# Direct update of the block inverse in the RWKV chunk solve, and interleaved first three weight units for the retention and up projections

A Trainium2 kernel in raw Bass, reviewed for correctness before it was run.

## The reference

~~~python
import jax, jax.numpy as jnp
from jax import lax
import numpy as np
D_MODEL = 1024
BATCH = 1
SEQ = 512
DEPTH = 2
CHUNK = 64
RET_HEADS = 4
RET_HEAD_DIM = 128
RET_WIDTH = RET_HEADS * RET_HEAD_DIM
RWKV_HEADS = 8
RWKV_HEAD_DIM = 64
RWKV_WIDTH = RWKV_HEADS * RWKV_HEAD_DIM
DECAY_LORA = 64
AAA_LORA = 64
MV_LORA = 32
GATE_LORA = 160
D_FF = 2816
CONV_WIDTH = 3
ROPE_BASE = 10000.0
LN_EPS = 1e-5
RET_NORM_EPS = 1e-6
LNX_EPS = 64e-5
DEEPNORM_ALPHA = (2 * DEPTH) ** 0.25
DEEPNORM_BETA = (8 * DEPTH) ** -0.25
RWKV_SHIFT_WIDTH = 3 * RWKV_WIDTH + DECAY_LORA + AAA_LORA + GATE_LORA
IN_WIDTH = 4 * RET_WIDTH + RWKV_SHIFT_WIDTH + 2 * D_MODEL
kernel_name = 'hybrid_retention_rwkv7_deepnorm'
def _split(t, sizes):
    out, o = [], 0
    for s in sizes:
        out.append(t[..., o:o + s])
        o += s
    return out
def _layer_norm(x, g, b):
    xf = x.astype(jnp.float32)
    xc = xf - jnp.mean(xf, -1, keepdims=True)
    var = jnp.mean(xc * xc, -1, keepdims=True)
    return xc * lax.rsqrt(var + LN_EPS) * g.astype(jnp.float32) + b.astype(jnp.float32)
def _token_shift(z, mu):
    z_prev = jnp.pad(z[:, :-1], ((0, 0), (1, 0), (0, 0)))
    return z + mu * (z_prev - z)
def _rotary(t, pos):
    half = t.shape[-1] // 2
    inv_freq = ROPE_BASE ** (-jnp.arange(half, dtype=jnp.float32) / half)
    ang = pos[:, None] * inv_freq[None, :]
    cos = jnp.cos(ang)[None, :, None, :]
    sin = jnp.sin(ang)[None, :, None, :]
    t1, t2 = t[..., :half], t[..., half:]
    return jnp.concatenate([t1 * cos - t2 * sin, t1 * sin + t2 * cos], -1)
def _retention_core(q, k, v):
    B, S, H, Dh = q.shape
    N = S // CHUNK
    log_g = jnp.log(1.0 - 2.0 ** (-5.0 - jnp.arange(H, dtype=jnp.float32)))
    idx = jnp.arange(CHUNK, dtype=jnp.float32)
    intra_decay = jnp.exp(log_g[:, None, None] * jnp.abs(idx[:, None] - idx[None, :]))
    q_decay = jnp.exp(log_g[None, :] * (idx[:, None] + 1.0))
    k_decay = jnp.exp(log_g[None, :] * (CHUNK - 1.0 - idx[:, None]))
    chunk_decay = jnp.exp(log_g * CHUNK)
    qc = q.reshape(B, N, CHUNK, H, Dh)
    kc = k.reshape(B, N, CHUNK, H, Dh)
    vc = v.reshape(B, N, CHUNK, H, Dh)
    scores = jnp.einsum('bnchd,bnshd->bnhcs', qc, kc) * intra_decay
    intra = jnp.einsum('bnhcs,bnshd->bnchd', scores, vc)
    def step(R, inp):
        qi, ki, vi = inp
        cross = jnp.einsum('bchd,bhde->bche', qi, R) * q_decay[None, :, :, None]
        R = R * chunk_decay[None, :, None, None] + jnp.einsum(
            'bchd,bche->bhde', ki * k_decay[None, :, :, None], vi)
        return R, cross
    R0 = jnp.zeros((B, H, Dh, Dh), jnp.float32)
    xs = (jnp.moveaxis(qc, 1, 0), jnp.moveaxis(kc, 1, 0), jnp.moveaxis(vc, 1, 0))
    _, cross = lax.scan(step, R0, xs)
    cross = jnp.moveaxis(cross, 0, 1)
    return (intra + cross).reshape(B, S, H, Dh)
def _retention_branch(q, k, v, g, pos, w_o):
    B, S, _ = q.shape
    shp = (B, S, RET_HEADS, RET_HEAD_DIM)
    qh = _rotary(q.astype(jnp.float32).reshape(shp), pos)
    kh = _rotary(k.astype(jnp.float32).reshape(shp), pos) * RET_HEAD_DIM ** -0.5
    vh = v.astype(jnp.float32).reshape(shp)
    o = _retention_core(qh, kh, vh)
    o = o * lax.rsqrt(jnp.mean(o * o, -1, keepdims=True) + RET_NORM_EPS)
    o = o.reshape(B, S, RET_WIDTH) * jax.nn.silu(g.astype(jnp.float32))
    return o.astype(q.dtype) @ w_o
def _rwkv7_recurrence(r, w, k, v, a, b):
    B, S, H, N = r.shape
    def step(state, inp):
        r_t, w_t, k_t, v_t, a_t, b_t = inp
        sa = jnp.einsum('bhij,bhj->bhi', state, a_t)
        state = (state * w_t[:, :, None, :] + sa[..., None] * b_t[:, :, None, :]
                 + v_t[..., None] * k_t[:, :, None, :])
        y = jnp.einsum('bhij,bhj->bhi', state, r_t)
        return state, y
    xs = tuple(jnp.moveaxis(t, 1, 0) for t in (r, w, k, v, a, b))
    _, y = lax.scan(step, jnp.zeros((B, H, N, N), jnp.float32), xs)
    return jnp.moveaxis(y, 0, 1)
def _rwkv7_branch(z, v_first, vres, w0, w2, a0, a2, g2, k_k, k_a, r_k, lnx_g, lnx_b, w_o):
    B, S, _ = z.shape
    f32 = jnp.float32
    r, k, v, wl, al, gl = _split(z, [RWKV_WIDTH] * 3 + [DECAY_LORA, AAA_LORA, GATE_LORA])
    w_log = -jax.nn.softplus(-(w0 + jnp.tanh(wl) @ w2)) - 0.5
    decay = jnp.exp(-jnp.exp(w_log.astype(f32)))
    a = jax.nn.sigmoid(a0 + al @ a2)
    if vres is None:
        v_first = v
    else:
        vl, v0, v2 = vres
        v = v + (v_first - v) * jax.nn.sigmoid(v0 + vl @ v2)
    g = jax.nn.sigmoid(gl) @ g2
    def heads(t):
        return t.astype(f32).reshape(B, S, RWKV_HEADS, RWKV_HEAD_DIM)
    kk = heads(k * k_k)
    kk = kk / jnp.maximum(jnp.sqrt(jnp.sum(kk * kk, -1, keepdims=True)), 1e-12)
    k = k * (1.0 + (a - 1.0) * k_a)
    rh, kh, vh, ah = heads(r), heads(k), heads(v), heads(a)
    y = _rwkv7_recurrence(rh, heads(decay), kh, vh, -kk, kk * ah)
    yc = y - jnp.mean(y, -1, keepdims=True)
    yn = yc * lax.rsqrt(jnp.mean(yc * yc, -1, keepdims=True) + LNX_EPS)
    yn = yn.reshape(B, S, RWKV_WIDTH) * lnx_g + lnx_b
    bonus = jnp.sum(rh * kh * r_k, -1, keepdims=True) * vh
    y = yn + bonus.reshape(B, S, RWKV_WIDTH)
    return (y * g).astype(z.dtype) @ w_o, v_first
def _causal_dwconv(z, w, b):
    S = z.shape[1]
    zp = jnp.pad(z, ((0, 0), (CONV_WIDTH - 1, 0), (0, 0)))
    out = zp[:, 0:S] * w[0]
    for j in range(1, CONV_WIDTH):
        out = out + zp[:, j:j + S] * w[j]
    return out + b
def setup_inputs(seed: int = 0) -> dict:
    key = jax.random.key(seed)
    ks = iter(jax.random.split(key, 40))
    f32 = jnp.float32
    L, D = DEPTH, D_MODEL
    beta = DEEPNORM_BETA
    def nrm(shape, scale):
        return jax.random.normal(next(ks), shape, f32) * scale
    x = nrm((BATCH, SEQ, D), 1.0)
    col_scale = np.ones((IN_WIDTH,), np.float32)
    col_scale[2 * RET_WIDTH:3 * RET_WIDTH] = beta
    rv = 4 * RET_WIDTH + 2 * RWKV_WIDTH
    col_scale[rv:rv + RWKV_WIDTH] = beta
    w_in = nrm((L, D, IN_WIDTH), D ** -0.5) * jnp.asarray(col_scale)
    mu_shift = jax.random.uniform(next(ks), (L, RWKV_SHIFT_WIDTH), f32)
    w_vres_in = nrm((L - 1, D, MV_LORA), D ** -0.5)
    mu_vres = jax.random.uniform(next(ks), (L - 1, MV_LORA), f32)
    v0 = 1.0 + nrm((L - 1, RWKV_WIDTH), 0.1)
    v2 = nrm((L - 1, MV_LORA, RWKV_WIDTH), MV_LORA ** -0.5)
    w0 = jax.random.uniform(next(ks), (L, RWKV_WIDTH), f32, -3.0, 0.0)
    w2 = nrm((L, DECAY_LORA, RWKV_WIDTH), 0.5 * DECAY_LORA ** -0.5)
    a0 = nrm((L, RWKV_WIDTH), 0.1)
    a2 = nrm((L, AAA_LORA, RWKV_WIDTH), AAA_LORA ** -0.5)
    g2 = nrm((L, GATE_LORA, RWKV_WIDTH), GATE_LORA ** -0.5)
    k_k = 0.85 + nrm((L, RWKV_WIDTH), 0.05)
    k_a = 1.0 + nrm((L, RWKV_WIDTH), 0.05)
    r_k = nrm((L, RWKV_HEADS, RWKV_HEAD_DIM), 0.1)
    lnx_g = 1.0 + nrm((L, RWKV_WIDTH), 0.05)
    lnx_b = nrm((L, RWKV_WIDTH), 0.02)
    w_ret_o = nrm((L, RET_WIDTH, D), RET_WIDTH ** -0.5 * beta)
    w_rwkv_o = nrm((L, RWKV_WIDTH, D), RWKV_WIDTH ** -0.5 * beta)
    w_out = nrm((L, D, D), D ** -0.5 * beta)
    ln1_g = 1.0 + nrm((L, D), 0.05)
    ln1_b = nrm((L, D), 0.02)
    w_up = nrm((L, D, 2 * D_FF), D ** -0.5)
    conv_w = nrm((L, CONV_WIDTH, D_FF), CONV_WIDTH ** -0.5)
    conv_b = nrm((L, D_FF), 0.02)
    w_down = nrm((L, D_FF, D), D_FF ** -0.5 * beta)
    ln2_g = 1.0 + nrm((L, D), 0.05)
    ln2_b = nrm((L, D), 0.02)
    return {'x': x, 'w_in': w_in, 'mu_shift': mu_shift, 'w_vres_in': w_vres_in,
            'mu_vres': mu_vres, 'v0': v0, 'v2': v2, 'w0': w0, 'w2': w2, 'a0': a0,
            'a2': a2, 'g2': g2, 'k_k': k_k, 'k_a': k_a, 'r_k': r_k, 'lnx_g': lnx_g,
            'lnx_b': lnx_b, 'w_ret_o': w_ret_o, 'w_rwkv_o': w_rwkv_o, 'w_out': w_out,
            'ln1_g': ln1_g, 'ln1_b': ln1_b, 'w_up': w_up, 'conv_w': conv_w,
            'conv_b': conv_b, 'w_down': w_down, 'ln2_g': ln2_g, 'ln2_b': ln2_b}
def reference(x, w_in, mu_shift, w_vres_in, mu_vres, v0, v2, w0, w2, a0, a2, g2, k_k, k_a,
              r_k, lnx_g, lnx_b, w_ret_o, w_rwkv_o, w_out, ln1_g, ln1_b, w_up, conv_w,
              conv_b, w_down, ln2_g, ln2_b):
    dtype = x.dtype
    S = x.shape[1]
    pos = jnp.arange(S, dtype=jnp.float32)
    v_first = None
    for l in range(DEPTH):
        if l == 0:
            h = x @ w_in[0]
            vres_in = None
        else:
            h = x @ jnp.concatenate([w_in[l], w_vres_in[l - 1]], axis=1)
        q, k, v, g_ret, rw, gate_a, gate_b = _split(
            h, [RET_WIDTH] * 4 + [RWKV_SHIFT_WIDTH, D_MODEL, D_MODEL])
        if l > 0:
            vl = _token_shift(h[..., IN_WIDTH:], mu_vres[l - 1])
            vres_in = (vl, v0[l - 1], v2[l - 1])
        ret_out = _retention_branch(q, k, v, g_ret, pos, w_ret_o[l])
        rwkv_out, v_first = _rwkv7_branch(
            _token_shift(rw, mu_shift[l]), v_first, vres_in, w0[l], w2[l], a0[l], a2[l],
            g2[l], k_k[l], k_a[l], r_k[l], lnx_g[l], lnx_b[l], w_rwkv_o[l])
        mixed = jax.nn.sigmoid(gate_a) * ret_out + jax.nn.sigmoid(gate_b) * rwkv_out
        x = _layer_norm(DEEPNORM_ALPHA * x + mixed @ w_out[l], ln1_g[l], ln1_b[l]).astype(dtype)
        up = x @ w_up[l]
        gate = _causal_dwconv(up[..., :D_FF], conv_w[l], conv_b[l])
        ffn = (jax.nn.silu(gate) * up[..., D_FF:]) @ w_down[l]
        x = _layer_norm(DEEPNORM_ALPHA * x + ffn, ln2_g[l], ln2_b[l]).astype(dtype)
    return x
_drawn_inputs = setup_inputs
def setup_inputs(seed=0):
    import zlib
    import numpy as np
    out = dict(_drawn_inputs(seed))
    spreads = {}
    factors = {'w_vres_in': 4.002,
     'mu_vres': 8.0,
     'v0': 33.599,
     'v2': 3.998,
     'w2': 8.0,
     'a0': 8.0,
     'k_k': 37.069,
     'k_a': 8.0,
     'r_k': 7.391,
     'lnx_g': 8.0,
     'lnx_b': 32.353,
     'conv_b': 8.0}
    for name, (base, spread) in spreads.items():
        noise = np.random.default_rng([zlib.crc32(name.encode()), seed]).standard_normal(out[name].shape)
        drawn = base * np.exp(spread * noise) if base else spread * noise
        out[name] = __import__('jax').numpy.asarray(drawn.astype(out[name].dtype))
    for name, factor in factors.items():
        out[name] = (out[name] * factor).astype(out[name].dtype)
    return out
~~~

## The kernel before

This version passed the check below.

Parts that the change does not touch are left out, as marked.

~~~python
from contextlib import ExitStack
import concourse.bass as bass
from concourse import mybir
F32 = mybir.dt.float32
F32R = mybir.dt.float32r
ACT = mybir.ActivationFunctionType
ALU = mybir.AluOpType
P = 128
LAYERS = 2
D = 1024
T = 512
KT = D // P
CH = 64
NCH = T // CH
RH = 4
RW_TILES = 4
FF = 2816
FT = FF // P
RING = 3
ALPHA = (2 * LAYERS) ** 0.25
LN_EPS, RET_EPS, LNX_EPS = 1e-5, 1e-6, 64e-5
LOG_DECAY = 0.6065306597126334
U_RET, U_RETV, U_LORA, U_RKV, U_GA, U_GB, U_OUT, U_UP, U_DOWN = 0, 12, 16, 19, 31, 43, 55, 63, 107
UNITS = 129
ALL_UNITS = LAYERS * UNITS
# ... lines 26 to 28 left out
NPAR = 2216
K_ID, K_ONE, K_BLK, K_MASK, K_LEV, K_SCAN, K_EPS = 0, 128, 256, 384, 512, 896, 1408
NCONST = 1416
# ... lines 32 to 52 left out
def build(nc, x_d, w_d, par_d, const_d, tab_d, out_d):
    with ExitStack() as ctx:
# ... lines 55 to 57 left out
        KB = 1024
# ... lines 59 to 71 left out
        R = o
# ... lines 73 to 131 left out
        ps = ctx.enter_context(nc.psum_tensor("ps", [P, 8, 512], F32))
        def sem(name):
            return ctx.enter_context(nc.semaphore(name))
# ... lines 135 to 180 left out
        HALF = (slice(0, T // 2), slice(T // 2, T))
        Z_BANK, T_BANK = (4, 0), (3, 1)
        O_BANKS = ((0, 3), (4, 5))
        C2 = CH // 2
        def quarter(ap, row, col):
            return ap[row:row + C2].rearrange("q (h t) -> q h t", t=CH)[:, :, col:col + C2]
        block = ctx.enter_context(nc.Block())
# ... lines 188 to 208 left out
        def _(pool):
            def low(s, n, first=False):
                pool.wait_ge(hi_ready, n + 1)
                if not first:
                    pool.wait_ge(unit_done, n - 1)
                nc.gpsimd.tensor_tensor(lo[s][:, :], raw[s][:, :], hi[s][:, :], ALU.subtract).then_inc(lo_ready, 1)
            for s in range(RING):
                low(s, s, True)
# ... lines 217 to 222 left out
        def _(a):
            A = nc.scalar.activation
            def split_x(j, src):
                A(xh[:, j, :], src, ACT.Copy).then_inc(x_hi, 1)
            def split(s, n, turn):
                a.wait_ge(raw_loaded[s], 16 * turn + 16)
                A(hi[s][:, :], raw[s][:, :], ACT.Copy).then_inc(hi_ready, 1)
            split(0, 0, 0)
            for j in range(KT):
# ... lines 232 to 238 left out
            with a.Fori(0, LAYERS) as l:
                u0 = l * UNITS
                t0 = l * (UNITS // RING)
                def unit(k, i=None, each=0):
                    m = k + RING
                    n, turn = u0 + m, t0 + m // RING
                    if i is not None:
                        n, turn = n + i * each, turn + i * (each // RING)
                    a.wait_ge(unit_done, n - 1)
                    split(m % RING, n, turn)
                def gated_wait(s, v):
                    a.wait_ge(s, v)
                    a.sem_inc(gate_ac, 1)
                a.wait_ge(x_split, 16 * l + 8)
                a.dma_start(par[:, :], par_d[bass.ds(l, 1)].rearrange("a p n -> (a p) n")).then_inc(par_loaded, 16)
                for i in range(2):
                    a.dma_start(tab[i][:, :], tab_d[i]).then_inc(tab_loaded[i], 16)
                with a.Fori(0, RH) as h:
                    for part in range(2):
                        unit(U_RET + part, h, 3)
                        scale = 1.0 if part == 0 else float(P) ** -0.5
                        a.wait_ge(ret_in, 12 * l + 3 * h + part + 1)
                        A(tmp[part][0:64, :], ps[64:128, part, :], ACT.Copy, scale=scale)
                        A(tmp[part][64:128, :], ps[0:64, part, :], ACT.Copy, scale=scale).then_inc(ret_evac, 1)
                    unit(U_RET + 2, h, 3)
                    a.wait_ge(ret_in, 12 * l + 3 * h + 3)
                    A(tmp[2][:, :], ps[:, 2, :], ACT.Sigmoid).then_inc(ret_evac, 1)
                a.wait_ge(ret_in, 12 * l + 15)
                for i in range(2):
                    a.dma_start(tab[i][:, :], tab_d[2 + i]).then_inc(tab_loaded[i], 16)
                for k in range(4):
                    unit(U_RETV + k)
                for t in range(4):
                    A(vn[:, t, :], ps[:, 3 + t, :], ACT.Copy).then_inc(v_nat, 1)
                a.wait_ge(cleared, 4 * l + 4)
                a.wait_ge(const_loaded, 16)
                for k in range(3):
                    unit(U_LORA + k)
                    A(zl[:, k, 1:T + 1], ps[:, (U_LORA + k) % RING, :], ACT.Copy).then_inc(z_evac, 1)
                a.wait_ge(z_shifted, 15 * l + 3)
                A(zl[0:64, 0, 1:T + 1], zl[0:64, 0, 1:T + 1], ACT.Tanh).then_inc(lora_act, 1)
                A(zl[:, 1, 1:T + 1], zl[:, 1, 1:T + 1], ACT.Sigmoid).then_inc(lora_act, 1)
                A(zl[0:32, 2, 1:T + 1], zl[0:32, 2, 1:T + 1], ACT.Sigmoid).then_inc(lora_act, 1)
                for p in range(RW_TILES):
                    for k, z in enumerate((zr, zk, zv)):
# ... lines 284 to 292 left out
                        first = CH if z is zv else 1
                        A(z[:, p, first:first + T], ps[:, (U_RKV + k) % RING, :], ACT.Copy).then_inc(z_evac, 1)
                        if k == 2:
                            a.wait_ge(o_sum, 4 * l + p + 1)
# ... lines 297 to 305 left out
                for p in range(4):
                    a.wait_ge(kk_raw, 4 * l + p + 1)
                    a.wait_ge(scanned, 4 * l + p + 1)
                    A(bon[:, p, :], kn[:, p, :], ACT.Square).then_inc(kk_sq, 1)
                for h in range(RH):
                    a.wait_ge(o_norm, 4 * l + h + 1)
                    A(oh[:, h, :], o_ret[:, h, :], ACT.Copy).then_inc(o_hi, 1)
                for p in range(4):
                    a.wait_ge(v_mixed, 4 * l + p + 1)
# ... lines 315 to 317 left out
                for p in range(4):
                    a.wait_ge(kk_sum, 4 * l + p + 1)
                    A(bon[:, p, :], ps[:, 4 + p, :], ACT.Sqrt).then_inc(kk_root, 1)
                with a.Fori(0, 4) as m:
                    for k in range(2):
                        unit(U_GA + k, m, 3)
# ... lines 324 to 326 left out
                def stage(c, b):
                    a.sem_inc(gate_ac, 1)
                    for dst, z, off in (
                            (vc[:, :, CH:2 * CH], zv, CH), (bkc[:, :, 0, :], ka_, 0), (bkc[:, :, 1, :], zk, 1),
                            (arc[b][:, :, 0, :], kn, 0), (arc[b][:, :, 1, :], zr, 1)):
                        if isinstance(c, int):
                            src = z[:, :, off + c * CH:off + (c + 1) * CH]
                        else:
                            src = z[:, :, bass.ds(c * CH + off, CH)]
                        A(dst, src, ACT.Copy).then_inc(chunk_in, 1)
                def by_token(k, b):
                    for i, dst in enumerate((vz[b], bkn[b])):
                        a.wait_ge(tr_done, 2 * (8 * l + k) + i + 1)
                        A(dst[:, :], ps[:, (5, 2)[i], :], ACT.Copy).then_inc(tr_evac, 1)
                def z1_copy(k, level):
                    for half in range(2):
                        a.wait_ge(z1_done, 12 * (8 * l + k) + 2 * level + half + 1)
                        dst, src = z1[:, HALF[half]], ps[0:CH, Z_BANK[half], HALF[half]]
                        if level == 5:
                            dst, src = quarter(dst, C2, 0), quarter(src, C2, 0)
                        A(dst, src, ACT.Copy).then_inc(z1_ready, 1)
                def x_copy(k, level):
                    for half in range(2):
                        a.wait_ge(t_done, 8 * (8 * l + k) + 2 * level - 1 + half)
                        A(xx[:, HALF[half]], ps[0:CH, T_BANK[half], HALF[half]], ACT.Copy).then_inc(xx_ready, 1)
                def rhs_copy(k):
                    a.wait_ge(rhs_done, 8 * l + k + 1)
                    A(rhs[0:CH, :], ps[CH:P, 4, :], ACT.Copy).then_inc(rhs_ready, 1)
                def y_copy(c, k):
                    gated_wait(y_done, 8 * l + k + 1)
                    if isinstance(c, int):
                        dst = zr[:, :, 1 + c * CH:1 + (c + 1) * CH]
                    else:
                        dst = zr[:, :, bass.ds(c * CH + 1, CH)]
                    A(dst, ps[:, 6, 0:4 * CH].rearrange("q (p t) -> q p t", p=4), ACT.Copy).then_inc(y_evac, 1)
                a.wait_ge(scaled, 4 * l + 4)
                stage(0, 0)
                by_token(0, 0)
                for level in range(1, 6):
                    z1_copy(0, level)
                    if level < 4:
                        x_copy(0, level)
                def chunk(c, b, k, last=False):
                    if not last:
                        a.wait_ge(tr_done, 2 * (8 * l + k) + 2)
                        if not (isinstance(k, int) and k == 0):
                            a.wait_ge(y_done, 8 * l + k)
                            a.wait_ge(vrow_ready, 8 * l + k)
                        stage(c + 1, 1 - b)
                    rhs_copy(k)
                    if not last:
                        by_token(k + 1, 1 - b)
                    y_copy(c, k)
                    if not last:
                        for level in range(1, 6):
                            z1_copy(k + 1, level)
                            if level < 4:
                                x_copy(k + 1, level)
                chunk(0, 0, 0)
                with a.Fori(0, 3) as i:
                    chunk(2 * i + 1, 1, 2 * i + 1)
                    chunk(2 * i + 2, 0, 2 * i + 2)
                chunk(7, 1, 7, True)
                for p in range(4):
                    a.wait_ge(g_done, 4 * l + p + 1)
                    A(kn[:, p, :], ps[:, p % 2, :], ACT.Copy).then_inc(g_evac, 1)
                for p in range(4):
                    a.wait_ge(y_cent, 4 * l + p + 1)
                    A(tmp[p][:, :], zr[:, p, 1:T + 1], ACT.Square).then_inc(y_sq, 1)
                for g in range(KT):
                    unit(U_GB + g)
                    A(gb[:, g, :], ps[:, 1 + g % 2, :], ACT.Sigmoid).then_inc(mix_act, 1)
                    if g == 0:
                        for p in range(4):
                            a.wait_ge(y_var, 4 * l + p + 1)
                            A(tmp[p][:, :], ps[:, 4 + p, :], ACT.Sqrt, scale=1.0 / CH,
                              bias=cst[:, K_EPS + 2:K_EPS + 3]).then_inc(y_root, 1)
                    if 3 <= g <= 6:
                        a.wait_ge(y_out, 4 * l + g - 2)
                        A(yh[:, g - 3, :], zr[:, g - 3, 1:T + 1], ACT.Copy).then_inc(y_hi, 1)
                for m in range(4):
                    unit(U_GB + KT + m)
                    for k in range(2):
                        a.wait_ge(mix_sum, 8 * l + 2 * m + k + 3)
                        A(mh[:, 2 * m + k, :], tmp[k][:, :], ACT.Copy).then_inc(mix_hi, 1)
                def norm(n, beta):
                    for j in range(KT):
# ... lines 414 to 428 left out
                def ff_pair(b, u, j, i=None):
# ... lines 430 to 443 left out
                    dst = ah[:, j, :] if isinstance(j, int) else ah[:, bass.ds(j, 1), :].rearrange("q a t -> q (a t)")
                    A(dst, fa[:, :], ACT.Copy).then_inc(ff_hi, 1)
                with a.Fori(0, 7) as i:
                    for k in range(3):
# ... lines 448 to 468 left out
        def _(v):
            V = nc.vector
# ... lines 471 to 479 left out
            for j in range(KT):
                v.wait_ge(x_hi, j + 1)
                V.tensor_tensor(xl[:, j, :], x_sum[:, j, :], xh[:, j, :], ALU.subtract).then_inc(x_split, 1)
            with v.Fori(0, LAYERS) as l:
                step.layer(l)
                u0 = l * UNITS
                for i in range(2):
                    v.wait_ge(tab_loaded[i], 48 * l + 16)
                v.wait_ge(x_split, 16 * l + 8)
                v.sem_inc(gate_dve, 1)
                with v.Fori(0, RH) as h:
                    step.enter(h, 4)
                    for part in range(2):
# ... lines 493 to 497 left out
                        settle()
                        V.tensor_tensor(dst, dst, tmp[part][:, :], ALU.add).then_inc(ret_in, 1)
                    dst = gs[:, bass.ds(h, 1), :].rearrange("q a t -> q (a t)")
                    v.wait_ge(ret_evac, 12 * l + 3 * h + 3)
                    V.tensor_tensor(dst, ps[:, 2, :], tmp[2][:, :], ALU.mult).then_inc(ret_in, 1)
                    step.leave(RH)
                V.memset(zr[:, :, 0:1], 0.0).then_inc(cleared, 1)
# ... lines 505 to 600 left out
                with v.Fori(0, 4) as m:
# ... lines 602 to 629 left out
                    for k in range(2):
                        v.wait_ge(gate_act, 8 * l + 2 * m + k + 3)
                        v.wait_ge(unit_done, u0 + U_GA + 3 * m + 4)
                        src = ps[:, (0, 3)[k], :]
                        V.tensor_tensor(ma_tile(m, k), src, tmp[k][:, :], ALU.mult).then_inc(gate_mul, 1)
                    v.wait_ge(bon_sum, 4 * l + m + 1)
                    V.tensor_tensor(bm, ps[:, 5, :], tile(zv, m, CH), ALU.mult).then_inc(bon_done, 1)
# ... lines 637 to 649 left out
                def lt(k, b, level):
                    n = 8 * l + k
                    src = am[b][0:CH, :, :, 0:CH].rearrange("q a h t -> q (a h) t")
                    if level:
                        v.wait_ge(z1_done, 12 * n + 2 * level)
                    dst, mask_ = ltm[0:CH, :].rearrange("q (h t) -> q h t", h=8), level_mask(b, level)
                    if level == 5:
                        dst, src, mask_ = (z[0:C2, :, C2:CH] for z in (dst, src, mask_))
                    V.tensor_tensor(dst, src, mask_, ALU.mult).then_inc(lt_ready, 1)
                def masked(k, b):
                    for par_ in range(2):
# ... lines 661 to 663 left out
                    v.wait_ge(a_masked, 2 * (8 * l + k) + 2)
                def grow(k, b, level):
                    c8 = 8 * l + k
                    h4 = (lambda ap: ap.rearrange("q (h t) -> q h t", h=4))
                    if level == 0:
                        v.wait_ge(lt_ready, 6 * c8 + 1)
                        for half in HALF:
                            V.tensor_tensor(h4(xt[b][:, half]), h4(ltm[0:CH, half]), over(ident64, 4), ALU.add)\
                                .then_inc(xt_ready, 1)
                        for half in range(2):
                            v.wait_ge(z1_done, 12 * c8 + half + 1)
                            V.tensor_tensor(h4(xx[:, HALF[half]]), h4(ps[0:CH, Z_BANK[half], HALF[half]]),
                                            over(ident64, 4), ALU.add).then_inc(xx_ready, 1)
                        v.wait_ge(xt_ready, 12 * c8 + 2)
                        lt(k, b, 1)
                        return
                    if level < 5:
                        lt(k, b, level + 1)
                    if level == 4:
                        for half in range(2):
                            v.wait_ge(t_done, 8 * c8 + 2 * level - 1 + half)
                            dst = quarter(xx[:, HALF[half]], 0, 0)
                            src = quarter(ps[0:CH, T_BANK[half], HALF[half]], 0, 0)
                            V.tensor_tensor(dst, src, dst, ALU.add).then_inc(xx_ready, 1)
                    for half in range(2):
                        v.wait_ge(tt_done, 10 * c8 + 2 * level - 1 + half)
                        dst, src = xt[b][:, HALF[half]], ps[CH:P, T_BANK[half], HALF[half]]
                        if level == 5:
                            dst, src = quarter(dst, 0, C2), quarter(src, 0, C2)
                        V.tensor_tensor(dst, src, dst, ALU.add).then_inc(xt_ready, 1)
                def v_rows(k, b):
                    V.tensor_copy(uv[CH:P, :], vz[b][CH:P, :]).then_inc(vrow_ready, 1)
                def u_copy(k):
                    v.wait_ge(u_done, 8 * l + k + 1)
                    V.tensor_copy(uv[0:CH, :], ps[0:CH, 5, :]).then_inc(u_ready, 1)
                def state(c, k):
                    v.wait_ge(h_done, 8 * l + k + 1)
                    v.wait_ge(y_done, 8 * l + k + 1)
                    do(V.tensor_tensor(ht[:, :, :], ps[:, 7, 0:4 * CH].rearrange("q (p i) -> q p i", p=4),
                                       hc[:, :, :], ALU.add))
                    settle()
# ... lines 705 to 709 left out
                    for half in range(2):
                        r = slice(half * CH, half * CH + CH)
                        do(V.tensor_tensor(hbd[r, :, r], ht[r], scale[r], ALU.mult))
                    V.tensor_tensor(hc[:, :, :], ht[:, :, :], scale, ALU.mult).then_inc(h_ready, 1)
# ... lines 714 to 765 left out
                for m in range(4):
                    v.wait_ge(unit_done, u0 + U_GB + KT + m + 2)
                    if m:
                        v.wait_ge(mix_split, 8 * l + 2 * m + 2)
# ... lines 770 to 798 left out
                def norm(n, gamma, beta):
# ... lines 800 to 814 left out
                    def low(j):
                        v.wait_ge(x_hi, 8 * n + j + 9)
                        V.scalar_tensor_tensor(out=xl[:, j, :], in0=x_sum[:, j, :],
                                               scalar=par[:, beta + j:beta + j + 1], in1=xh[:, j, :],
                                               op0=ALU.add, op1=ALU.subtract).then_inc(x_split, 1)
                    for j in range(KT):
                        V.scalar_tensor_tensor(out=x_sum[:, j, :], in0=x_sum[:, j, :],
# ... lines 822 to 829 left out
                for j in range(KT):
                    v.wait_ge(unit_done, u0 + U_OUT + j + 2)
                    residual(j, (j + 6) % 8)
                norm(2 * l, C_L1G, C_L1B)
                v.wait_ge(x_split, 16 * l + 16)
                do(V.memset(cg[0][:, 0:2], 0.0))
                settle()
                def ff_pair(b, u, j, i=None):
# ... lines 838 to 852 left out
                    up = u0 + u + 3 if i is None else u0 + u + 3 + 6 * i
                    v.wait_ge(unit_done, up)
                    V.tensor_tensor(fa[:, :], ps[:, (u + 1) % RING, :], cc[b][:, :], ALU.mult).then_inc(ff_prod, 1)
                    v.wait_ge(ff_hi, n + 1)
# ... lines 857 to 868 left out
                for j in range(KT):
                    if j < KT - 1:
                        v.wait_ge(down_done, 7 * l + j + 1)
                    else:
                        v.wait_ge(unit_done, u0 + UNITS + 1)
                    residual(j, j)
                norm(2 * l + 1, C_L2G, C_L2B)
                step.end()
            v.wait_ge(x_split, 16 * LAYERS + 8)
            for j in range(4, KT):
                V.tensor_tensor(x_sum[:, j, :], xh[:, j, :].bitcast(F32), xl[:, j, :].bitcast(F32), ALU.add)\
                    .then_inc(x_whole, 1)
        @block.tensor
        def _(pe):
            MM = nc.tensor.matmul
            def split_product(out, w, x, k, start, stop, last=None):
                (wh, wl), (xh_, xl_) = w, x
                MM(out, wh, xh_, start=start, stop=False)
                MM(out, wl, xh_, start=False, stop=False)
                ins = MM(out, wh, xl_, start=False, stop=stop)
                if last is not None:
                    ins.then_inc(last, 1)
            pe.sem_inc(unit_done, 1)
            with pe.Fori(0, LAYERS) as l:
                u0 = l * UNITS
                def unit_ready(k, i=None, each=0):
                    n = u0 + k + 1
                    pe.wait_ge(lo_ready, n if i is None else n + i * each)
                def dense(k, bank, i=None, each=0, x=None, x_steps=None, x_ready=x_split):
                    unit_ready(k, i, each)
                    s = k % RING
                    for t in range(KT):
                        if x_steps is not None:
                            pe.wait_ge(x_ready, x_steps + t + 1)
                        w = [z[:, t * P:(t + 1) * P] for z in (hi[s], lo[s])]
                        split_product(ps[:, bank, :], w, [z[:, t, :] for z in (x or (xh, xl))], t, t == 0,
                                      t == KT - 1, unit_done if t == KT - 1 else None)
                def half_dense(k, i, each, x, banks):
                    unit_ready(k, i, each)
                    s = k % RING
                    for n in range(2):
                        for t in range(4):
                            w = [z[:, (4 * n + t) * P:(4 * n + t + 1) * P] for z in (hi[s], lo[s])]
                            split_product(ps[:, banks[n], :], w, [z[:, t, :] for z in x], t, t == 0, t == 3,
                                          unit_done if n == 1 and t == 3 else None)
                with pe.Fori(0, RH) as h:
                    for k in range(3):
                        pe.wait_ge(ret_in, 12 * l + 3 * h + k + 1)
                        dense(U_RET + k, k, h, 3, x_steps=16 * l if k == 0 else None)
                for k in range(4):
                    unit_ready(U_RETV + k)
                    s = (U_RETV + k) % RING
                    for t in range(4):
                        for kk in range(2):
                            kt = 2 * k + kk
                            last = t == 3 and kk == 1
                            tok = slice(t * P, (t + 1) * P)
                            wc = slice(kk * 512, kk * 512 + 512)
                            out = ps[:, 3 + t, :]
                            MM(out, xh[:, kt, tok], hi[s][:, wc], start=kt == 0, stop=False)
                            MM(out, xh[:, kt, tok], lo[s][:, wc], start=False, stop=False)
                            ins = MM(out, xl[:, kt, tok], hi[s][:, wc], start=False, stop=kt == KT - 1)
                            if last:
                                ins.then_inc(unit_done, 1)
                pe.wait_ge(const_loaded, 16)
                pe.wait_ge(ret_in, 12 * l + 15)
                for k in range(3):
                    dense(U_LORA + k, (U_LORA + k) % RING)
                def scores(n):
                    h, s = n // 4, n % 4
                    if n < 2:
                        pe.wait_ge(v_nat, 4 * l + 4)
                    else:
                        pe.wait_ge(sc_ready, 16 * l + n - 1)
                    MM(ps[:, 3 + n % 2, 0:T - P * s], qk[:, RH + h, s * P:(s + 1) * P], qk[:, h, s * P:T],
                       start=True, stop=True).then_inc(st_done, 1)
                def output(n):
                    h, s = n // 4, n % 4
                    pe.wait_ge(sc_ready, 16 * l + n + 1)
                    if s == 0 and h:
                        pe.wait_ge(o_sq, 4 * l + h)
                    MM(ps[:, 5, s * P:T], vn[:, s, h * P:(h + 1) * P], tmp[n % 2][:, 0:T - P * s],
# ... lines 951 to 998 left out
                def products(k, b):
                    n = 8 * l + k
                    for i in range(2):
                        pe.wait_ge(chunk_in, 5 * n + (1, 3)[i])
                        for p in range(4):
                            src = bkc[:, p, :, :].rearrange("q a t -> q (a t)") if i else vc[:, p, :]
                            ins = nc.tensor.transpose(ps[:, (5, 2)[i], p * P:(p + 1) * P], src, ident)
                        ins.then_inc(tr_done, 1)
                    if not (isinstance(k, int) and k == 0):
                        pe.wait_ge(xt_ready, 12 * n)
                    pe.wait_ge(chunk_in, 5 * n + 5)
                    for par_ in range(2):
                        r = slice(par_ * CH, par_ * CH + CH)
                        for p in range(4):
                            ins = MM(ps[:, par_, p * P:(p + 1) * P], bkc[r, p, :, :].rearrange("q a t -> q (a t)"),
                                     arc[b][r, p, :, :].rearrange("q a t -> q (a t)"), start=True, stop=True)
                        ins.then_inc(a_done, 1)
                def wait64(s, value):
                    pe.wait_ge(s, value)
                    pe.sem_inc(gate_pe, 1)
                H8 = [(h % 2) * 4 + h // 2 for h in range(8)]
                def z1_mm(k, b, level):
                    n = 8 * l + k
                    wait64(lt_ready, 6 * n + level + 1)
                    for half in range(2):
                        if level:
                            wait64(xx_ready, 10 * n + 2 * level - 1 + half)
                        for h in range(4 * half, 4 * half + 4):
                            c = slice(h * CH, (h + 1) * CH)
                            out = ps[0:CH, Z_BANK[half], c]
                            if level == 0:
                                ins = nc.tensor.transpose(out, ltm[0:CH, c], ident64)
                            elif level == 5:
                                w, x = slice(h * CH + C2, (h + 1) * CH), slice(h * CH, h * CH + C2)
                                ins = MM(ps[C2:CH, Z_BANK[half], x], ltm[0:C2, w], xx[0:C2, x], start=True, stop=True)
                            else:
                                ins = MM(out, ltm[0:CH, c], xx[:, c], start=True, stop=True)
                        ins.then_inc(z1_done, 1)
                def t_mm(k, b, level):
                    n = 8 * l + k
                    for half in range(2):
                        pe.wait_ge(xt_ready, 12 * n + 2 * level - 1 + half)
                        wait64(z1_ready, 10 * n + 2 * level - 1 + half)
                        if level == 4:
                            for h in range(4 * half, 4 * half + 4):
                                r, c = slice(0, C2), slice(h * CH, h * CH + C2)
                                ins = MM(ps[r, T_BANK[half], c], xt[b][r, c], z1[r, c], start=True, stop=True)
                            ins.then_inc(t_done, 1)
                    for half in range(2):
                        for h in range(4 * half, 4 * half + 4):
                            r, c, t = slice(0, CH), slice(h * CH, (h + 1) * CH), slice(h * CH, (h + 1) * CH)
                            out = ps[CH:P, T_BANK[half], c]
                            if level == 5:
                                r, c, t = slice(C2, CH), slice(h * CH, h * CH + C2), slice(h * CH + C2, (h + 1) * CH)
                                out = ps[CH:CH + C2, T_BANK[half], t]
                            ins = MM(out, z1[r, c], xt[b][r, t], start=True, stop=True)
                        ins.then_inc(tt_done, 1)
                    if level < 4:
                        for half in range(2):
                            wait64(xt_ready, 12 * n + 2 * level + 1 + half)
                            for h in range(4 * half, 4 * half + 4):
                                c = slice(h * CH, (h + 1) * CH)
                                ins = nc.tensor.transpose(ps[0:CH, T_BANK[half], c], xt[b][:, c], ident64)
                            ins.then_inc(t_done, 1)
                def am_of(b, h):
                    return am[b][:, h % 2, h // 2, :]
                def col(h):
                    return slice(H8[h] * CH, (H8[h] + 1) * CH)
                def s1(k, b):
                    n = 8 * l + k
                    first = isinstance(k, int) and k == 0
                    if not first:
                        pe.wait_ge(h_ready, n)
                        pe.wait_ge(y_evac, n)
                        pe.wait_ge(rhs_ready, n)
                    pe.wait_ge(a_masked, 2 * n + 2)
                    pe.wait_ge(tr_evac, 2 * n + 2)
                    for h in range(8):
                        MM(ps[CH:P, 4, col(h)], arc[b][:, h // 2, 0, :], hbd[:, h // 2, (h % 2) * CH:(h % 2) * CH + CH],
                           start=True, stop=False)
                        ins = MM(ps[CH:P, 4, col(h)], am_of(b, h)[:, 0:CH], vz[b][:, h * CH:(h + 1) * CH],
                                 start=False, stop=True)
                    ins.then_inc(rhs_done, 1)
                def s2(k, b, last):
                    n = 8 * l + k
                    if not last:
                        pe.wait_ge(tr_evac, 2 * n + 3)
                    pe.wait_ge(xt_ready, 12 * n + 12)
                    wait64(rhs_ready, n + 1)
                    for h in range(8):
                        ins = MM(ps[0:CH, 5, h * CH:(h + 1) * CH], xt[b][:, col(h)], rhs[0:CH, col(h)], start=True,
                                 stop=True)
                    ins.then_inc(u_done, 1)
                def s34(k, b):
# ... lines 1093 to 1095 left out
                    for h in range(8):
                        c = slice(h * CH, (h + 1) * CH)
                        r = slice((h % 2) * CH, (h % 2) * CH + CH)
                        ins = MM(ps[r, 7, (h // 2) * CH:(h // 2 + 1) * CH], bkn[b][:, c], uv[:, c], start=True,
                                 stop=True)
# ... lines 1101 to 1149 left out
                for g in range(KT):
                    pe.wait_ge(mix_act, 8 * l + g + 1)
                    if g == 1:
                        pe.wait_ge(y_cent, 4 * l + 4)
                    dense(U_GB + g, 1 + g % 2)
                    if g == 0:
                        for p in range(4):
# ... lines 1157 to 1162 left out
                    if m >= 2:
                        pe.wait_ge(mix_sum, 8 * l + 2 * m)
                    half_dense(U_GB + KT + m, None, 0, (yh, yl), O_BANKS[m % 2])
                for j in range(KT):
                    dense(U_OUT + j, (j + 6) % 8, x=(mh, ml), x_steps=8 * l + 2 if j == 0 else None,
                          x_ready=mix_split)
                def norm(n):
                    pe.wait_ge(ln_acc, n + 1)
                    MM(ps[:, 4, :], ones, tmp[0][:, :], start=True, stop=True).then_inc(ln_mean, 1)
                    for i in range(4):
                        pe.wait_ge(ln_pair, 4 * n + i + 1)
                        MM(ps[:, 5, :], ones, tmp[2 * i % 4][:, :], start=i == 0, stop=i == 3).then_inc(ln_var, 1)
                norm(2 * l)
                def bank_free(k, i):
                    if k % 2:
                        pe.wait_ge(ff_gate, 22 * l + 3 * i + k // 2 + 2)
                    else:
                        pe.wait_ge(ff_prod, 22 * l + 3 * i + k // 2 + 1)
                with pe.Fori(0, 7) as i:
                    for k in range(6):
                        bank_free(k, i)
                        dense(U_UP + k, (U_UP + k) % RING, i, 6, x_steps=16 * l + 8 if k == 0 else None)
                for k in range(2):
                    bank_free(k, 7)
                    dense(U_UP + 42 + k, k)
                def down(u, k, start, stop, i=None):
                    unit_ready(u, i, 3)
                    s = u % RING
                    pick = (lambda z: z[:, k, :] if isinstance(k, int)
                            else z[:, bass.ds(k, 1), :].rearrange("q a t -> q (a t)"))
                    for n in (*range(2, 8), 0, 1):
                        if start and n == 0:
                            pe.wait_ge(ff_prod, 22 * l + 24)
                        w = [z[:, n * P:(n + 1) * P] for z in (hi[s], lo[s])]
                        split_product(ps[:, n, :], w, (pick(ah), pick(al)), None, start, stop,
                                      unit_done if n == 1 else None)
                pe.wait_ge(ff_split, 22 * l + 22)
                down(U_DOWN, 0, True, False)
                pe.sem_inc(gate_pe, 1)
                with pe.Fori(0, 6) as i:
                    for k in range(3):
                        down(U_DOWN + 1 + k, 3 * i + k + 1, False, False, i)
                pe.wait_ge(ff_split, 22 * l + 23)
                for n, k in [(n, k) for k in range(3) for n in range(4)] + [(n, k) for n in range(4, 8)
                                                                          for k in range(3)]:
                    u = U_DOWN + 19 + k
                    if n == 0:
                        unit_ready(u)
                    w = [z[:, n * P:(n + 1) * P] for z in (hi[u % RING], lo[u % RING])]
                    done = unit_done if n == 7 else down_done if k == 2 else None
                    split_product(ps[:, n, :], w, (ah[:, 19 + k, :], al[:, 19 + k, :]), None, False, k == 2, done)
                norm(2 * l + 1)
def _layout(inputs):
    import numpy as np
    f = {k: np.asarray(v) for k, v in inputs.items()}
    zero = np.float32(0)
# ... lines 1219 to 1313 left out
def kernel(**inputs):
# ... lines 1315 to 1322 left out
    args = [nc.dram_tensor(n, a.shape, F32, kind="ExternalInput").ap() for n, a in arrays.items()]
    args.append(nc.dram_tensor("out_t", (D, T), F32, kind="ExternalOutput").ap())
# ... lines 1325 to 1328 left out
~~~

## The change

The chunk solve keeps an inverse `xx` and its transpose `xt`. Levels 1 to 3 now compute the update of `xx` directly as `xt^T @ z1` and add it on the Vector engine, as level 4 already did, in place of transposing the finished `xt` and copying it on the Scalar engine. This takes a PE, ACT and DVE round trip out of each of levels 1 to 3. At the two places where the PE waits for the layer norm to deliver `x` tile by tile, `ramp` runs three weight units side by side in three banks, so that each of the first four arriving tiles feeds three times as many matmuls.

~~~diff
--- before.py
+++ after.py
@@ -344,12 +344,8 @@
                         dst, src = z1[:, HALF[half]], ps[0:CH, Z_BANK[half], HALF[half]]
                         if level == 5:
                             dst, src = quarter(dst, C2, 0), quarter(src, C2, 0)
                         A(dst, src, ACT.Copy).then_inc(z1_ready, 1)
-                def x_copy(k, level):
-                    for half in range(2):
-                        a.wait_ge(t_done, 8 * (8 * l + k) + 2 * level - 1 + half)
-                        A(xx[:, HALF[half]], ps[0:CH, T_BANK[half], HALF[half]], ACT.Copy).then_inc(xx_ready, 1)
                 def rhs_copy(k):
                     a.wait_ge(rhs_done, 8 * l + k + 1)
                     A(rhs[0:CH, :], ps[CH:P, 4, :], ACT.Copy).then_inc(rhs_ready, 1)
                 def y_copy(c, k):
@@ -363,10 +359,8 @@
                 stage(0, 0)
                 by_token(0, 0)
                 for level in range(1, 6):
                     z1_copy(0, level)
-                    if level < 4:
-                        x_copy(0, level)
                 def chunk(c, b, k, last=False):
                     if not last:
                         a.wait_ge(tr_done, 2 * (8 * l + k) + 2)
                         if not (isinstance(k, int) and k == 0):
@@ -379,10 +373,8 @@
                     y_copy(c, k)
                     if not last:
                         for level in range(1, 6):
                             z1_copy(k + 1, level)
-                            if level < 4:
-                                x_copy(k + 1, level)
                 chunk(0, 0, 0)
                 with a.Fori(0, 3) as i:
                     chunk(2 * i + 1, 1, 2 * i + 1)
                     chunk(2 * i + 2, 0, 2 * i + 2)
@@ -678,13 +670,13 @@
                         lt(k, b, 1)
                         return
                     if level < 5:
                         lt(k, b, level + 1)
-                    if level == 4:
                         for half in range(2):
                             v.wait_ge(t_done, 8 * c8 + 2 * level - 1 + half)
-                            dst = quarter(xx[:, HALF[half]], 0, 0)
-                            src = quarter(ps[0:CH, T_BANK[half], HALF[half]], 0, 0)
+                            dst, src = xx[:, HALF[half]], ps[0:CH, T_BANK[half], HALF[half]]
+                            if level == 4:
+                                dst, src = quarter(dst, 0, 0), quarter(src, 0, 0)
                             V.tensor_tensor(dst, src, dst, ALU.add).then_inc(xx_ready, 1)
                     for half in range(2):
                         v.wait_ge(tt_done, 10 * c8 + 2 * level - 1 + half)
                         dst, src = xt[b][:, HALF[half]], ps[CH:P, T_BANK[half], HALF[half]]
@@ -902,20 +894,35 @@
                             pe.wait_ge(x_ready, x_steps + t + 1)
                         w = [z[:, t * P:(t + 1) * P] for z in (hi[s], lo[s])]
                         split_product(ps[:, bank, :], w, [z[:, t, :] for z in (x or (xh, xl))], t, t == 0,
                                       t == KT - 1, unit_done if t == KT - 1 else None)
+                def ramp(k, banks, x_steps):
+                    for s in range(RING):
+                        unit_ready(k + s)
+                    steps = [(t, s) for t in range(4) for s in range(RING)]
+                    steps += [(t, s) for s in range(RING) for t in range(4, KT)]
+                    for n, (t, s) in enumerate(steps):
+                        if n < 16 and s == 0:
+                            pe.wait_ge(x_split, x_steps + t + 1)
+                        slot = (k + s) % RING
+                        w = [z[:, t * P:(t + 1) * P] for z in (hi[slot], lo[slot])]
+                        split_product(ps[:, banks[s], :], w, (xh[:, t, :], xl[:, t, :]), t, t == 0, t == KT - 1,
+                                      unit_done if t == KT - 1 else None)
                 def half_dense(k, i, each, x, banks):
                     unit_ready(k, i, each)
                     s = k % RING
                     for n in range(2):
                         for t in range(4):
                             w = [z[:, (4 * n + t) * P:(4 * n + t + 1) * P] for z in (hi[s], lo[s])]
                             split_product(ps[:, banks[n], :], w, [z[:, t, :] for z in x], t, t == 0, t == 3,
                                           unit_done if n == 1 and t == 3 else None)
-                with pe.Fori(0, RH) as h:
+                pe.wait_ge(ret_in, 12 * l + 3)
+                ramp(U_RET, (0, 1, 2), 16 * l)
+                pe.sem_inc(gate_pe, 1)
+                with pe.Fori(1, RH) as h:
                     for k in range(3):
                         pe.wait_ge(ret_in, 12 * l + 3 * h + k + 1)
-                        dense(U_RET + k, k, h, 3, x_steps=16 * l if k == 0 else None)
+                        dense(U_RET + k, k, h, 3)
                 for k in range(4):
                     unit_ready(U_RETV + k)
                     s = (U_RETV + k) % RING
                     for t in range(4):
@@ -1038,29 +1045,26 @@
                     n = 8 * l + k
                     for half in range(2):
                         pe.wait_ge(xt_ready, 12 * n + 2 * level - 1 + half)
                         wait64(z1_ready, 10 * n + 2 * level - 1 + half)
-                        if level == 4:
+                        if level < 5:
                             for h in range(4 * half, 4 * half + 4):
-                                r, c = slice(0, C2), slice(h * CH, h * CH + C2)
+                                r, c = slice(0, CH), slice(h * CH, (h + 1) * CH)
+                                if level == 4:
+                                    r, c = slice(0, C2), slice(h * CH, h * CH + C2)
                                 ins = MM(ps[r, T_BANK[half], c], xt[b][r, c], z1[r, c], start=True, stop=True)
                             ins.then_inc(t_done, 1)
                     for half in range(2):
                         for h in range(4 * half, 4 * half + 4):
-                            r, c, t = slice(0, CH), slice(h * CH, (h + 1) * CH), slice(h * CH, (h + 1) * CH)
+                            c, r = slice(h * CH, (h + 1) * CH), slice(0, CH)
                             out = ps[CH:P, T_BANK[half], c]
                             if level == 5:
-                                r, c, t = slice(C2, CH), slice(h * CH, h * CH + C2), slice(h * CH + C2, (h + 1) * CH)
-                                out = ps[CH:CH + C2, T_BANK[half], t]
-                            ins = MM(out, z1[r, c], xt[b][r, t], start=True, stop=True)
+                                c, r = slice(h * CH, h * CH + C2), slice(C2, CH)
+                                out = ps[CH:CH + C2, T_BANK[half], h * CH + C2:(h + 1) * CH]
+                                ins = MM(out, z1[r, c], xt[b][r, h * CH + C2:(h + 1) * CH], start=True, stop=True)
+                            else:
+                                ins = MM(out, z1[r, c], xt[b][r, c], start=True, stop=True)
                         ins.then_inc(tt_done, 1)
-                    if level < 4:
-                        for half in range(2):
-                            wait64(xt_ready, 12 * n + 2 * level + 1 + half)
-                            for h in range(4 * half, 4 * half + 4):
-                                c = slice(h * CH, (h + 1) * CH)
-                                ins = nc.tensor.transpose(ps[0:CH, T_BANK[half], c], xt[b][:, c], ident64)
-                            ins.then_inc(t_done, 1)
                 def am_of(b, h):
                     return am[b][:, h % 2, h // 2, :]
                 def col(h):
                     return slice(H8[h] * CH, (H8[h] + 1) * CH)
@@ -1177,12 +1181,19 @@
                     if k % 2:
                         pe.wait_ge(ff_gate, 22 * l + 3 * i + k // 2 + 2)
                     else:
                         pe.wait_ge(ff_prod, 22 * l + 3 * i + k // 2 + 1)
-                with pe.Fori(0, 7) as i:
+                for k in range(3):
+                    bank_free(k, 0)
+                ramp(U_UP, [(U_UP + k) % RING for k in range(3)], 16 * l + 8)
+                for k in range(3, 6):
+                    bank_free(k, 0)
+                    dense(U_UP + k, (U_UP + k) % RING)
+                pe.sem_inc(gate_pe, 1)
+                with pe.Fori(1, 7) as i:
                     for k in range(6):
                         bank_free(k, i)
-                        dense(U_UP + k, (U_UP + k) % RING, i, 6, x_steps=16 * l + 8 if k == 0 else None)
+                        dense(U_UP + k, (U_UP + k) % RING, i, 6)
                 for k in range(2):
                     bank_free(k, 7)
                     dense(U_UP + 42 + k, k)
                 def down(u, k, start, stop, i=None):
~~~

## The check

The check is the build for the chip, then a run in the instruction-level simulator with its race detector on. The run must end, and the outputs must be finite and agree with the reference within bounds. The ways it can end:

A. it passes
B. a data race: two accesses to the same memory (SBUF, PSUM or DRAM) that nothing orders, a PSUM bank conflict among them
C. a semaphore race: a wait that different increments can meet, or an increment or clear that is not ordered with a wait and can change what the wait sees
D. deadlock or hang: instructions wait on each other for ever, whether the build finds the cycle, the simulator stops, or the run times out
E. NaN or inf turns up in an output or on the way
F. wrong values: finite, but they differ from the reference by more than the check allows
G. a read of memory that was never written or still holds another tile's data, or an access out of bounds
H. the build refuses the kernel: no space, an operand or instruction that the hardware rules do not allow, or a check of the builder such as low-precision accumulation
I. the chip stops the program with an error

## The review, before the run

**Algebra of the solve.** `z1 = ltm^T xx`. The old path computed `xt += z1^T xt` and then transposed it. The transpose of that increment is `xt^T z1`, which is what `MM(ps[r, T_BANK[half], c], xt[b][r, c], z1[r, c], ...)` gives. Both increments use `xt` from before the update, because DVE rewrites `xt` only after `tt_done`. Level 4 keeps its 32-row quarter and level 5 its old slices. Safe.

**Counts per chunk.**
- `t_done`: levels 1 to 4, two each, is 8. DVE waits `8 * c8 + 2 * level - 1 + half`, which runs from 1 to 8.
- `xx_ready`: two at level 0 plus two at levels 1 to 4 is 10, now all from DVE. `z1_mm` waits `10 * n + 2 * level - 1 + half`, which runs from 1 to 10.
- `tt_done` stays at 10 and `xt_ready` at 12.
- With `if level == 4:` removed, the add loop falls under `if level < 5:`, so level 5 does not wait on `t_done`.

**Reuse of `ps[0:CH, T_BANK]`.** DVE reads it before `xx_ready` of level L. The PE waits on that in `z1_mm(L+1)`, ahead of `t_mm(L+1)`. Across chunks, `products` waits `xt_ready, 12 * n`, which follows the level 4 read in DVE order.

**Same bank, two engines.** DVE reads partitions 0–63 of bank 3 or 1 while the PE writes `ps[CH:P, T_BANK[half], c]`. These are different 32-partition quadrants. The Trainium skill's PSUM page says that collisions are per bank and quadrant. Level 4 already had this overlap and passed.

**SBUF hazards.**
- `xx`: its PE readers, `z1_mm(L)`, precede `t_done(L)`. The DVE read-modify-write of its own earlier result is ordered through `xx_ready`, the PE and `t_done`.
- `xt`: both products that read a half come before that half's `tt_done`.
- `z1`: ACT overwrites it after `z1_done(L+1)`, which follows `t_mm(L)` on the PE. Levels 4 to 5 already relied on exactly this.
- `ltm`: `lt` still waits for `z1_done` of the level before.

**Lost ordering.** The trailing `wait64(xt_ready, ...)` is gone. The next `t_mm` waits on `xt_ready` itself, and `s2` waits for `12 * n + 12`. No new cycle appears: `t_done` and `tt_done` come from the same `t_mm`, and `xx_ready` already depended on the same `grow` call through the transposes.

**`ramp`, data and banks.** The first 12 steps cover t 0 to 3 for three slots, then each slot runs t 4 to 7. Slot 0 always meets a new t first, and its last new tile is at n = 15, so `n < 16 and s == 0` waits for all eight tiles. Three accumulation groups are open, but in three different banks, so no `start=True` clears another's bits. `unit_done` rises in unit order at n = 15, 19 and 23. Slots are 0, 1, 2 in both uses, since 63 and 129 are multiples of 3.

**`ramp`, deadlock.** All three `unit_ready` waits come first. Those units are split by the ACT calls for the three units before them (units 0 to 2 of the first layer ahead of the layer loop), which wait for earlier matmuls and for the weight loads. The ring holds three slots, so nothing needs the ramp to finish first.

`ret_in >= 12 * l + 3` is met on entry. There are 12 increments per layer, and the existing wait for `12 * l + 15` forces an initial 3.

**Least trusted place.** The up projection now calls `bank_free` for k = 0, 1, 2 before any matmul. The values are `ff_prod >= 22l+1`, `ff_gate >= 22l+2` and `ff_prod >= 22l+2`. The old wait for `ff_prod` at `22 * l + 24` with 22 pairs per layer forces an initial `ff_prod` of 2. For `ff_gate` the seed is not shown. Unit K odd reuses the bank of the gate in pair (K−3)/2, and the wait equals exactly that count if the seed is 2. A seed of 1 would hang here.

**Loops.** `Fori(1, RH)` and `Fori(1, 7)` use absolute indices, so `n + i * each` still fits. Units 3 to 5 of the up projection are unrolled with their own bank waits. `gate_pe` has no waiter in the code shown.

**Numerics.** Both copies use the same rounded factors, so they differ only by fp32 summation.

A 0.82, B 0.05, C 0.02, D 0.05, E 0.01, F 0.03, G 0.005, H 0.01, I 0.005

Forecast: A

## The result

The version passed the check.

## Which parts matter

Each of these was run through the same check:

- the change without its part at lines 348 to 351 (from `def x_copy(k, level):`) of the kernel before: passed the check
- the change without its part at lines 1049 to 1184 (from `r, c, t = slice(0, CH), slice(h * CH, (h + 1) * CH), slice(h * CH, (h `) of the kernel before: failed with a data race ("PsumBankConflict: PSUM bank conflict (core 0): DVE READ(ps) and the earlier PE WRITE(ps) both use PSUM bank 3, partitions 0-31, and nothing orders them: the earlier instruction is PE instruction #1156 and engine DVE is only synchronized with PE instructions through #1152. Two engines may not access one 2048-byte PSUM bank within the same 32-partition quadrant at the same time, reads included and whether or not their bytes overlap (here partitions 0-63 on PE and 0-63 on DVE): the bank is one single-ported RAM per partition and the hardware does not arbitr")

## Why

**The pairing of the two sides of the solve.** This is the part that a run decides. After the change, `t_mm` raises `t_done` twice at each of levels 1 to 4, which is 8 per chunk. DVE waits `8 * c8 + 2 * level - 1 + half`, which takes the values 1 to 8.

The run without the part at lines 1049 to 1184 restores the transposes at levels 1 to 3. They still end in `ins.then_inc(t_done, 1)`, while `if level < 5:` keeps the new products. That makes 8 + 6 = 14 increments against waits for 8. The two increments from level 1's transposes then satisfy DVE's level 2 waits, 3 and 4, before the level 2 products exist.

The tool's report fits this: a DVE read of bank 3, partitions 0-63, against a PE write of the same range. DVE is synchronized through #1152, four instructions before #1156. One half of `t_mm` is four matmuls, and `lt` has already waited on `z1_done` for the matmuls just before them. The trip itself is not named by the tool. In the full change each of these waits is met by the increment of its own product.

**Bank 3 and bank 1, partitions 0-63.** PE writes them in `t_mm`, and DVE reads them after `t_done`. The next write is at the next level, behind `wait64(xx_ready, 10 * n + 2 * level - 1 + half)` in `z1_mm`. `xx_ready` rises twice at level 0 and twice at each of levels 1 to 4, so the 10 per chunk survives the removal of `x_copy`. Before the next chunk, `products` waits `xt_ready, 12 * n`, which comes after the level 4 read in DVE's order.

**The numbers in `xx` and `xt`.** The transpose of `z1^T xt` is `xt^T z1`, so both increments come from the same old `xt`. At levels 1 to 4 DVE updates a half of `xt` after that half's `tt_done`, and it has waited for both halves of `t_done` before that.

**`ramp` and arriving tiles.** The first 12 steps run t 0 to 3 over three slots. Steps 12 to 15 are slot 0 with t 4 to 7. `if n < 16 and s == 0` therefore waits once for each of the eight tiles, before any slot uses that tile. A limit of 12 would have left tiles 4 to 7 without a wait.

**`ramp` and its banks.** The three open groups lie in three banks, so one `start=True` cannot clear another's bits. The first step's `x_split` wait also orders the ramp behind the residual adds that read banks 0 to 2, because the norm follows them on DVE. `unit_done` rises at steps 15, 19 and 23, in unit order, as the ring expects.

**Waiting for three banks at once.** For l = 0 the up projection now needs `ff_prod` at 1, `ff_gate` at 2 and `ff_prod` at 2 before any of its matmuls. The run ended, so both semaphores hold at least 2 by then; the lines that raise them before the first pair are left out. With `ff_gate` at 1, PE would wait for a gate that needs the matmul behind its own wait.

**What is not settled.** The run without lines 348 to 351 restores only an uncalled definition and decides nothing. Neither ramp was tested alone. The failing run's range also reaches into the up projection, but its report concerns the solve. The speed of the change is not run.

## On a chip

A run on the chip is not shown. DVE may read partitions 0-63 of a bank while PE writes partitions 64-127 of it; the Trainium skill's page "PSUM — Partial Sum Buffer" reports different quadrants of one bank as running clean on trn2, which supports this. Whether the direct update and the ramps save time there rests on nothing shown.

## The review in hindsight

The forecast was right. The step that decided it was the count per chunk: 8 `t_done`, 10 `xx_ready`, 10 `tt_done` and 12 `xt_ready`, each matched to its waits. The run with the transposes restored shows that the `t_done` match was essential.

One closing was thin. The review cleared the ramp's banks against each other's accumulation groups, but never named the earlier readers of banks 0 to 2, the residual adds before each norm. `pe.wait_ge(x_split, x_steps + t + 1)` on the first step closes that, since `x_split` reaches the awaited count only after those adds, where there are any.

The least trusted place, the seed of `ff_gate`, was worked out correctly as far as the printed lines allow. The pass shows that the value was at least 2 at the first wait.

## What to carry to other kernels

When a producer is replaced by another that raises the same semaphore, remove the old increments together with the old work and recount per trip. A surplus increment can satisfy a later wait early, and in the run above the result was a PSUM bank conflict and not a hang.
When several weight units are interleaved to share arriving inputs, check that every input tile has a wait before its first use, that the open accumulation groups lie in different banks, and that waits hoisted ahead of the first matmul need nothing from the matmuls behind them.
